# A change to a kernel

A Trainium2 kernel in raw Bass. Each change is traced through the code before it is run; then its result is given, and at the end why.

## The inputs

From the reference program:

~~~python
D_MODEL = 1024
BATCH = 1
SEQ = 2048
DEPTH = 2
N_META = 16
BLOCK = 128
ROPE_THETA = 10000.0
NORM_EPS = 1e-6
NEG_INF = -1e30
A_HEADS = 16
A_KV_HEADS = 2
A_HEAD_DIM = D_MODEL // A_HEADS
A_GROUP = A_HEADS // A_KV_HEADS
A_WINDOW = 128
A_Q_W = A_HEADS * A_HEAD_DIM
A_KV_W = A_KV_HEADS * A_HEAD_DIM
A_QKV = A_Q_W + 2 * A_KV_W
B_HEADS = 16
B_NOPE = 64
B_ROPE = 32
B_V = 64
B_Q_RANK = D_MODEL // 4
B_KV_RANK = D_MODEL // 8
B_IN = B_Q_RANK + B_KV_RANK + B_ROPE
N_GROUPS = 4
EXPERTS_PER_GROUP = 8
N_EXPERTS = N_GROUPS * EXPERTS_PER_GROUP
TOP_K = 2
D_EXPERT = D_MODEL // 4
MOE_BLOCK = 128
N_A_LAYERS = (DEPTH + 1) // 2
N_B_LAYERS = DEPTH // 2
kernel_name = "hybrid_swa_sink_mla_hier_moe_meta"
_drawn_inputs = setup_inputs
def setup_inputs(seed: int = 0) -> dict:
    key = jax.random.key(seed)
    ks = iter(jax.random.split(key, 32))
    f32 = jnp.float32
    def nrm(shape):
        return jax.random.normal(next(ks), shape, f32)
    def dense(shape, fan_in):
        return nrm(shape) * (fan_in ** -0.5)
    def gain(shape):
        return 1.0 + 0.02 * nrm(shape)
    return {
        "x": nrm((BATCH, SEQ, D_MODEL)),
        "meta_tokens": nrm((N_META, D_MODEL)),
        "attn_norm": gain((DEPTH, D_MODEL)),
        "ffn_norm": gain((DEPTH, D_MODEL)),
        "final_norm": gain((D_MODEL,)),
        "a_w_qkv": dense((N_A_LAYERS, D_MODEL, A_QKV), D_MODEL),
        "a_b_qkv": 0.02 * nrm((N_A_LAYERS, A_QKV)),
        "a_sinks": 0.5 * nrm((N_A_LAYERS, A_HEADS)),
        "a_w_o": dense((N_A_LAYERS, A_Q_W, D_MODEL), A_Q_W),
        "a_b_o": 0.02 * nrm((N_A_LAYERS, D_MODEL)),
        "b_w_in": dense((N_B_LAYERS, D_MODEL, B_IN), D_MODEL),
        "b_q_norm": gain((N_B_LAYERS, B_Q_RANK)),
        "b_kv_norm": gain((N_B_LAYERS, B_KV_RANK)),
        "b_w_uq": dense((N_B_LAYERS, B_Q_RANK, B_HEADS * (B_NOPE + B_ROPE)), B_Q_RANK),
        "b_w_ukv": dense((N_B_LAYERS, B_KV_RANK, B_HEADS * (B_NOPE + B_V)), B_KV_RANK),
        "b_w_o": dense((N_B_LAYERS, B_HEADS * B_V, D_MODEL), B_HEADS * B_V),
        "moe_w_group": dense((DEPTH, D_MODEL, N_GROUPS), D_MODEL),
        "moe_b_group": 0.01 * nrm((DEPTH, N_GROUPS)),
        "moe_w_router": dense((DEPTH, D_MODEL, N_EXPERTS), D_MODEL),
        "moe_b_router": 0.01 * nrm((DEPTH, N_EXPERTS)),
        "moe_w_gate": dense((DEPTH, N_EXPERTS, D_MODEL, D_EXPERT), D_MODEL),
        "moe_w_up": dense((DEPTH, N_EXPERTS, D_MODEL, D_EXPERT), D_MODEL),
        "moe_w_down": dense((DEPTH, N_EXPERTS, D_EXPERT, D_MODEL), D_EXPERT),
    }
def setup_inputs(seed=0):
    import zlib
    import numpy as np
    out = dict(_drawn_inputs(seed))
    spreads = {}
    factors = {'final_norm': 2.877,
     'a_sinks': 6.854,
     'b_q_norm': 5.696,
     'b_kv_norm': 6.176,
     'moe_b_group': 3.599}
    for name, (base, spread) in spreads.items():
        noise = np.random.default_rng([zlib.crc32(name.encode()), seed]).standard_normal(out[name].shape)
        drawn = base * np.exp(spread * noise) if base else spread * noise
        out[name] = __import__('jax').numpy.asarray(drawn.astype(out[name].dtype))
    for name, factor in factors.items():
        out[name] = (out[name] * factor).astype(out[name].dtype)
    return out
~~~

## The kernel

This version passes the check below. Parts that the changes do not touch are left out, as marked.

~~~python
import math
from contextlib import ExitStack
import concourse.bass as bass
import numpy as np
from concourse import mybir
F32 = mybir.dt.float32
F32R = mybir.dt.float32r
BF16 = mybir.dt.bfloat16
I32 = mybir.dt.int32
U32 = mybir.dt.uint32
ALU = mybir.AluOpType
ACT = mybir.ActivationFunctionType
AX = mybir.AxisListType
P = 128
D = 1024
DC = D // P
SEQ = 2048
META = 16
# ... lines 19 to 22 left out
HEADS, HD = 16, 64
QW, KVW = HEADS * HD, 2 * HD
QKV = QW + 2 * KVW
BAND = META + 2 * P
A_SCALE = HD ** -0.5
QR, KVR, ROPE = D // 4, D // 8, 32
B_IN = QR + KVR + ROPE
QD = HD + ROPE
# ... lines 31 to 35 left out
CAP = 160
# ... lines 37 to 41 left out
    def __init__(self, turn, c, unroll=2):
        self.turn, self.c, self.unroll = turn, c, unroll
    def back(self, k):
        return At(self.turn, self.c - k, self.unroll)
# ... lines 46 to 48 left out
    def live(self, total=NT):
        return self.turn is not None or 0 <= self.c < total
# ... lines 51 to 64 left out
    def count(self, per, more):
        return self.n * per + more
def over_steps(eng, first, last, loop_from, loop_to, body, unroll=2):
# ... lines 68 to 75 left out
class Space:
# ... lines 77 to 82 left out
    def sb(self, name, shape, dt=F32):
        return self.ctx.enter_context(self.nc.sbuf_tensor(f"{self.tag}_{name}", shape, dt))
    def ps(self, name, shape, dt=F32):
        return self.ctx.enter_context(self.nc.psum_tensor(f"{self.tag}_{name}", shape, dt))
    def sem(self, name):
        self.taken.append(self.nc.alloc_semaphore(f"{self.tag}_{name}"))
        return self.taken[-1]
    def sems(self, name, k):
        return [self.sem(f"{name}{i}") for i in range(k)]
# ... lines 92 to 99 left out
def attention_a(nc, io, dram):
    with ExitStack() as ctx:
# ... lines 102 to 105 left out
        GW = [512, 512, QKV - 1024]
        wst = s.sb("wst", [P, 2, QKV])
        w_hi, w_lo = s.sb("w_hi", [P, DC, QKV], F32R), s.sb("w_lo", [P, DC, QKV], F32R)
# ... lines 109 to 145 left out
        PRJ = s.ps("PRJ", [P, 512])
        S = s.ps("S", [P, 2, 2, 512])
# ... lines 148 to 159 left out
        x_high, x_split = s.sem("x_high"), s.sem("x_split")
# ... lines 161 to 174 left out
        flipped = s.sem("flipped")
# ... lines 176 to 180 left out
        def live(n):
            return 0 <= n < NT
# ... lines 183 to 186 left out
        with nc.Block() as block:
            @block.sync
            def _(sp):
# ... lines 190 to 220 left out
                for k in range(4):
                    for g in range(2):
                        at = META * (2 * k + g)
# ... lines 224 to 234 left out
            def _(pool):
# ... lines 236 to 249 left out
                def rope(n, lo, heads):
                    hi = lo + heads * HD
# ... lines 252 to 280 left out
            def _(act):
                def high(n, b):
# ... lines 283 to 328 left out
                for q in range(NP + 3):
                    n, k = divmod(q, PAIRS)
                    job(n, k)
                    if q < NP:
# ... lines 333 to 336 left out
                        if i == 0 and H >= 2:
                            act.wait_ge(flipped, 6 * (H - 2) + 6)
# ... lines 339 to 346 left out
                    if q % 4 == 2 and q >= 6:
                        H = (q - 6) // 4
                        act.wait_ge(flipped, 6 * H + 6)
                        if H >= 2:
                            act.wait_ge(o_ready, H - 1)
                        nc.scalar.copy(rb[:, H % 2, :], PT[:, 1, :]).then_inc(copied_act, 1)
                    u = q - 2
                    if 0 <= u < NP:
                        H, i = divmod(u, 4)
                        if i % 2:
                            act.wait_ge(flipped, flip_job(u) + 1)
                            if u >= 3:
                                act.wait_ge(summed, pv_count(u - 3))
                            nc.scalar.copy(pT[:, u % 3, :], PT[:, flip_job(u) % 2, :]).then_inc(copied_act, 1)
# ... lines 361 to 363 left out
            def _(dve):
                def low(n, b):
                    dve.wait_ge(x_high, 2 * n + 1 + b)
                    nc.vector.tensor_tensor(x_lo[:, 4 * b:4 * b + 4, :].rearrange("p c t -> p (c t)"), PRJ[:, :],
                                            x_hi[:, 4 * b:4 * b + 4, :].rearrange("p c t -> p (c t)").bitcast(F32), ALU.subtract).then_inc(x_split, 1)
                def add(n, g):
# ... lines 370 to 373 left out
                    to, r = slice(512 * g, 512 * g + min(GW[g], QW + KVW - 512 * g)), rstd[:, n % 2:n % 2 + 1]
# ... lines 375 to 387 left out
                def denominators(H):
                    dve.wait_ge(sink_exped, H + 1)
                    dve.wait_ge(exped, 4 * H + 4)
                    if H >= 2:
                        dve.wait_ge(flipped, 6 * (H - 2) + 6)
# ... lines 393 to 407 left out
                for c in range(DC):
                    dve.wait_ge(w_high, c + 1)
                    nc.vector.scalar_tensor_tensor(out=w_lo[:, c, :], in0=staged[c % NS], scalar=gcol[:, c:c + 1],
                                                   in1=w_hi[:, c, :].bitcast(F32), op0=ALU.mult, op1=ALU.subtract).then_inc(w_split, 1)
# ... lines 412 to 420 left out
                for q in range(NP + 4):
# ... lines 422 to 440 left out
                    if 0 <= u < NP:
                        H, i = divmod(u, 4)
                        if i % 2 == 0:
                            dve.wait_ge(flipped, flip_job(u) + 1)
# ... lines 445 to 447 left out
                        if i == 3:
                            dve.wait_ge(flipped, 6 * H + 5)
# ... lines 450 to 455 left out
            def _(pe):
# ... lines 457 to 469 left out
                def project(n, g):
# ... lines 471 to 476 left out
                    to, w = PRJ[:, 0:GW[g]], slice(512 * g, 512 * g + GW[g])
# ... lines 478 to 509 left out
                def spread(H):
# ... lines 511 to 516 left out
                    last.then_inc(flipped, 1)
# ... lines 518 to 520 left out
                for q in range(NP + 4):
# ... lines 522 to 537 left out
                    if 0 <= u < NP:
# ... lines 539 to 546 left out
                        last.then_inc(flipped, 1)
                        if i == 3:
                            pe.wait_ge(packed, H + 1)
                            pe.wait_ge(copied_dve, 3 * H + 2)
                            nc.tensor.transpose(PT[:, 0, 0:P], pmeta[:, H % 2, :], ident[:, :]).then_inc(flipped, 1)
# ... lines 552 to 574 left out
def project_and_route(nc, io, dram, keep, layer):
    with ExitStack() as ctx:
        s = Space(nc, ctx, f"pr{layer}")
        first = layer == 0
# ... lines 579 to 601 left out
        xT = s.sb("xT", [P, DC, P])
# ... lines 603 to 619 left out
        both = s.sb("both", [P, 2, EXPERTS], BF16)
# ... lines 621 to 633 left out
        w_in = s.sems("w_in", 4)
# ... lines 635 to 639 left out
        o_in = s.sems("o_in", 2)
        res_in = s.sems("res_in", 2)
# ... lines 642 to 660 left out
        scattered = s.sems("scattered", 2)
        h_out = s.sems("h_out", 2)
        xn_out = s.sems("xn_out", 2)
        with nc.Block() as block:
            @block.sync
            def _(sp):
                sp.dma_start(o[:, 0, :], dram["oT"][0:P, :]).then_inc(o_in[0], 16)
                for c in range(DC):
                    if c >= 4:
                        sp.wait_ge(w_split, c - 3)
                    if first:
                        for g in range(2):
                            at = QW // 2 * g + HD * c
                            sp.dma_start(wo[HD * g:HD * g + HD, c % 4, :], io["a_w_o"][0, at:at + HD, :]).then_inc(w_in[c % 4], 16)
# ... lines 675 to 761 left out
            def _(act):
# ... lines 763 to 771 left out
                for c in range(DC):
                    act.wait_ge(w_in[c % 4], 16 * (2 if first else 1) * (c // 4 + 1))
                    nc.scalar.copy(wo_hi[:, c, :], wo[:, c % 4, :]).then_inc(w_high, 1)
                def step(i):
# ... lines 776 to 784 left out
                    if j.live():
                        for b in range(2):
                            act.wait_ge(flipped_x, j.count(2, 1 + b))
                            nc.scalar.copy(xT[:, 4 * b:4 * b + 4, :].rearrange("p c t -> p (c t)"), TX[:, b, :]).then_inc(copied_x, 1)
# ... lines 789 to 797 left out
            def _(dve):
                def low_part(low, whole, high):
                    return nc.vector.tensor_tensor(low, whole, high.bitcast(F32), ALU.subtract)
# ... lines 801 to 806 left out
                for c in range(DC):
                    dve.wait_ge(w_high, c + 1)
                    low_part(wo_lo[:, c, :], wo[:, c % 4, :], wo_hi[:, c, :]).then_inc(w_split, 1)
# ... lines 810 to 959 left out
def experts(nc, io, dram, keep, layer):
    with ExitStack() as ctx:
# ... lines 962 to 976 left out
        xT = s.sb("xT", [P, 2, DC, CAP])
# ... lines 978 to 983 left out
        G = s.ps("G", [P, 2, 512])
        U = s.ps("U", [P, 2, 512])
        Y = s.ps("Y", [P, 2, 512])
        consts = s.sem("consts")
        held = s.sem("held")
        slot_in = s.sems("slot_in", 4)
        sources = s.sem("sources")
        listed = s.sem("listed")
        gu_in = s.sems("gu_in", 4)
        d_in = s.sems("d_in", 4)
        x_in = s.sems("x_in", 4)
        flipped = s.sem("flipped")
        x_act = s.sem("x_act")
        x_dve = s.sem("x_dve")
# ... lines 998 to 1004 left out
        y_out = s.sems("y_out", 2)
# ... lines 1006 to 1012 left out
        with nc.Block() as block:
# ... lines 1014 to 1044 left out
            def _(pool):
                def gather(e):
                    pool.wait_ge(sources, e.count(1, 1))
                    if e.after(4):
                        pool.wait_ge(flipped, e.back(4).count(3, 3))
# ... lines 1050 to 1074 left out
            def _(act):
                def step(e):
                    if e.live(EXPERTS):
                        act.wait_ge(flipped, e.count(3, 1))
                        nc.scalar.copy(xT[:, e.slot, 0:4, 0:P], T[:, e.c % 2, :].rearrange("p (c t) -> p c t", t=P)).then_inc(x_act, 1)
                        act.wait_ge(flipped, e.count(3, 3))
                        nc.scalar.copy(xT[:, e.slot, :, P:CAP].rearrange("p (j k) t -> p k j t", k=DC // QN),
                                       T[:, e.c % 2, 0:P * DC // QN].rearrange("p (k j t) -> p k j t", j=QN, t=REST)).then_inc(x_act, 1)
                    f, g = e.back(1), e.back(2)
                    if g.live(EXPERTS):
# ... lines 1085 to 1087 left out
                        nc.scalar.copy(wd_hi[:, :, :].rearrange("p c f -> p (c f)"), wd[:, g.slot4, :, :].rearrange("p c f -> p (c f)")).then_inc(d_high, 1)
# ... lines 1089 to 1093 left out
                    if g.live(EXPERTS):
# ... lines 1095 to 1097 left out
                        nc.scalar.copy(y[:, g.slot, 0:512], Y[:, g.c % 2, :]).then_inc(y_act, 1)
                        act.wait_ge(downed, g.count(3, 3))
                        nc.scalar.copy(yr[:, g.slot, :], Y[:, g.c % 2, 0:QD4]).then_inc(y_act, 1)
                over_steps(act, 0, 2 + EXPERTS, 4, EXPERTS, step, unroll=4)
            @block.vector
            def _(dve):
                def low_part(low, whole, high):
                    return nc.vector.tensor_tensor(low, whole, high.bitcast(F32), ALU.subtract)
# ... lines 1106 to 1119 left out
                def step(e):
                    if e.c == 0 and e.turn is None:
# ... lines 1122 to 1126 left out
                    if e.live(EXPERTS):
                        dve.wait_ge(flipped, e.count(3, 2))
                        nc.vector.tensor_copy(xT[:, e.slot, 4:8, 0:P], T[:, (1 + e.c) % 2, :].rearrange("p (c t) -> p c t", t=P)).then_inc(x_dve, 1)
                    f, g = e.back(1), e.back(2)
                    if g.live(EXPERTS):
                        dve.wait_ge(d_high, g.count(1, 1))
                        low_part(wd_lo[:, :, :].rearrange("p c f -> p (c f)"), wd[:, g.slot4, :, :].rearrange("p c f -> p (c f)"),
# ... lines 1134 to 1136 left out
                    if f.live(EXPERTS):
# ... lines 1138 to 1145 left out
                        low_part(h_lo[:, f.slot, :, :], h[:, f.slot, :, 0:P], h_hi[:, f.slot, :, :]).then_inc(h_ready, 1)
# ... lines 1147 to 1153 left out
            def _(pe):
                pe.wait_ge(consts, 32)
                def step(e):
                    if e.live(EXPERTS):
                        pe.wait_ge(x_in[e.slot4], (e.uses4 + 1) * 32)
                        for b in range(2):
                            if b == 0 and e.after(1):
                                pe.wait_ge(x_dve, e.count(1, 0))
                            if b == 1 and e.after(1):
                                pe.wait_ge(x_act, e.count(2, 0))
                            for c in range(4 * b, 4 * b + 4):
                                last = nc.tensor.transpose(T[:, (b + e.c) % 2, P * (c % 4):P * (c % 4) + P], x[:, e.slot4, P * c:P * c + P], ident[:, :])
                            last.then_inc(flipped, 1)
                        pe.wait_ge(x_act, e.count(2, 1))
                        for k in range(DC // QN):
                            last = nc.tensor.transpose(T[:, e.c % 2, P * k:P * k + P], xr[:, e.slot4, P * k:P * k + P], ident[:, :])
                        last.then_inc(flipped, 1)
                    f = e.back(1)
                    if f.live(EXPERTS):
                        pe.wait_ge(gu_in[f.slot4], (f.uses4 + 1) * 32)
                        pe.wait_ge(x_act, f.count(2, 2))
                        pe.wait_ge(x_dve, f.count(1, 1))
                        if f.after(2):
                            pe.wait_ge(h_ready, f.back(2).count(1, 1))
                        for w, out in ((wg, G), (wu, U)):
                            for k in range(FC):
                                for c in range(DC):
                                    last = nc.tensor.matmul(out[:, f.slot, CAP * k:CAP * k + CAP], w[:, f.slot4, c, P * k:P * k + P], xT[:, f.slot, c, :],
# ... lines 1182 to 1184 left out
                    if g.live(EXPERTS):
                        pe.wait_ge(d_split, g.count(1, 1))
                        pe.wait_ge(h_ready, g.count(1, 1))
                        for b in range(2):
                            if g.after(1):
                                pe.wait_ge(y_act if b else y_dve, g.count(2 if b else 1, 0))
                            for k in range(FC):
                                hi, lo = h_hi[:, g.slot, k, :], h_lo[:, g.slot, k, :]
                                w = slice(512 * b, 512 * b + 512)
                                to = Y[:, (b + g.c) % 2, :]
                                nc.tensor.matmul(to, hi, wd_hi[:, k, w], start=(k == 0), stop=False)
                                nc.tensor.matmul(to, hi, wd_lo[:, k, w], start=False, stop=False)
                                last = nc.tensor.matmul(to, lo, wd_hi[:, k, w], start=False, stop=(k == FC - 1))
# ... lines 1198 to 1205 left out
def combine_and_project_b(nc, io, dram, keep):
    with ExitStack() as ctx:
        s = Space(nc, ctx, "pb")
        win = s.sb("win", [P, DC, B_IN])
# ... lines 1210 to 1215 stand in the diff
        ident = s.sb("ident", [P, P])
        half = s.sb("half", [P, 2])
        h = s.sb("h", [P, 2, D])
        y = s.sb("y", [P, 2, 2, D])
        cs = s.sb("cs", [P, 4, 2 * ROPE])
        hsq = s.sb("hsq", [P, D])
# ... lines 1222 to 1235 stand in the diff
        qT = s.sb("qT", [QD, 2, HEADS, P])
# ... lines 1237 to 1243 stand in the diff
        summed = s.sem("summed")
        squared = s.sem("squared")
# ... lines 1246 to 1252 stand in the diff
        crstd_ready = s.sem("crstd_ready")
        cn_ready = s.sem("cn_ready")
        kpe_ready = s.sem("kpe_ready")
        cflipped = s.sem("cflipped")
        cT_ready = s.sem("cT_ready")
        kp = s.sem("kp")
        vp = s.sem("vp")
# ... lines 1260 to 1264 left out
        h_out, k_out, v_out, q_out = (s.sems(n, 2) for n in ("h_out", "k_out", "v_out", "q_out"))
        def columns(i):
            if i.turn is None:
                return slice(0, META) if i.c == 0 else slice(META + (i.c - 1) * P, META + i.c * P)
            return bass.ds(i.n * P - (P - META), P)
        with nc.Block() as block:
            @block.sync
            def _(sp):
# ... lines 1273 to 1279 left out
                    if i.after(4):
                        sp.wait_ge(roped, i.back(4).count(1, 1))
                    sp.dma_start(cs[:, i.slot4, :], rows(io["cs_b"], i)).then_inc(cs_in[i.slot4], 16)
                load(At(None, 0))
# ... lines 1284 to 1290 stand in the diff
                ukv = io["b_w_ukv"][0].rearrange("p (h a d) -> p h a d", a=2, d=HD)
                sp.dma_start(wuk[:, :].rearrange("p (h d) -> p h d", d=HD), ukv[:, :, 0, :]).then_inc(ups_in, 16)
                sp.dma_start(wuv[:, :].rearrange("p (h d) -> p h d", d=HD), ukv[:, :, 1, :]).then_inc(ups_in, 16)
                sp.dma_start(wuq[:, :, :], io["b_w_uq"][0].rearrange("(c p) n -> p c n", p=P)).then_inc(ups_in, 16)
                def step(i):
# ... lines 1296 to 1299 left out
                    if j.live():
                        sp.wait_ge(k_act, j.count(1, 1))
                        sp.wait_ge(k_dve, j.count(1, 1))
                        n = META if (j.turn is None and j.c == 0) else P
# ... lines 1304 to 1306 left out
                        sp.wait_ge(cT_ready, j.count(1, 1))
# ... lines 1308 to 1329 left out
            def _(pool):
# ... lines 1331 to 1343 left out
                def step(i):
                    k = i.back(2)
                    if k.live():
                        pool.wait_ge(q_act, k.count(2, 2))
                        pool.wait_ge(q_dve, k.count(1, 1))
                        x = q[:, k.slot, :].rearrange("p (h d) -> p h d", d=QD)[:, :, HD:QD]
                        rope(x, qrot[:, :, :], x, k, HEADS)
# ... lines 1351 to 1359 left out
                    if i.live():
                        pool.wait_ge(csquared, i.count(1, 1))
                        pool.sem_inc(held, 1)
                        for a, n in ((0, QR), (1, KVR)):
# ... lines 1364 to 1367 left out
                        if i.after(2):
                            pool.wait_ge(cflipped, i.back(2).count(1, 1))
                        rope(c[:, i.slot, QR + KVR:B_IN].rearrange("p (a d) -> p a d", a=1), krot[:, :].rearrange("p (a d) -> p a d", a=1),
                             kpe[:, i.slot, :].rearrange("p (a d) -> p a d", a=1), i, 1)
                        pool.drain().then_inc(kpe_ready, 1)
# ... lines 1373 to 1383 stand in the diff
                            act.wait_ge(k_out[j.slot], j.uses * 48)
                        nc.scalar.copy(kT[:, j.slot, 0:4, :].rearrange("p c t -> p (c t)"), B[:, 4, :]).then_inc(k_act, 1)
                        act.wait_ge(vp, j.count(2, 1))
                        if j.after(2):
                            act.wait_ge(v_out[j.slot], j.uses * 16)
                        nc.scalar.copy(v[:, j.slot, 0:512], B[:, 6, :]).then_inc(v_act, 1)
                    h_next = i.back(-1)
                    if h_next.live():
# ... lines 1392 to 1397 stand in the diff
                            act.wait_ge(cn_ready, i.back(2).count(1, 1))
                            act.wait_ge(kpe_ready, i.back(2).count(1, 1))
                        nc.scalar.copy(c[:, i.slot, :], B[:, 2, 0:B_IN]).then_inc(c_ready, 1)
                        act.drain()
                        nc.scalar.activation(hsq[:, 0:QR], c[:, i.slot, 0:QR], ACT.Square, accum_out=cssq[:, i.slot, 0:1])
                        nc.scalar.activation(hsq[:, QR:QR + KVR], c[:, i.slot, QR:QR + KVR], ACT.Square, accum_out=cssq[:, i.slot, 1:2])
                        act.drain().then_inc(csquared, 1)
                    k = i.back(2)
                    if k.live():
                        for a in (0, 2):
# ... lines 1408 to 1410 left out
                            nc.scalar.copy(qT[:, k.slot, 4 * a:4 * a + 4, :].rearrange("p c t -> p (c t)"), B[0:QD, 4 + a, :]).then_inc(qT_act, 1)
                    if j.live():
                        for a in (0, 2):
                            act.wait_ge(qp, j.count(3, a + 1))
                            nc.scalar.copy(q[:, j.slot, 512 * a:512 * a + 512], B[:, a, :]).then_inc(q_act, 1)
                over_steps(act, -1, 2 + NT, 4, NT - 1, step, unroll=4)
            @block.vector
            def _(dve):
                dve.wait_ge(gain_in, 16)
                def normalise(i):
# ... lines 1421 to 1428 left out
                    dve.drain().then_inc(summed, 1)
                    dve.wait_ge(rstd_ready, i.count(1, 1))
                    if i.after(1):
# ... lines 1432 to 1449 stand in the diff
                        dve.wait_ge(vp, j.count(2, 2))
                        if j.after(2):
                            dve.wait_ge(v_out[j.slot], j.uses * 16)
# ... lines 1453 to 1458 stand in the diff
                            dve.wait_ge(qflipped, k.count(4, a + 1))
                            if a == 1 and k.after(2):
                                dve.wait_ge(q_out[k.slot], k.uses * 16)
                            nc.vector.tensor_copy(qT[:, k.slot, 4 * a:4 * a + 4, :].rearrange("p c t -> p (c t)"), B[0:QD, 4 + a, :]).then_inc(qT_dve, 1)
                    if i.live():
                        if i.turn is None and i.c == 0:
                            dve.wait_ge(norms_in, 32)
                        dve.wait_ge(crstd_ready, i.count(1, 1))
                        if i.after(2):
                            dve.wait_ge(cflipped, i.back(2).count(1, 1))
                        nc.vector.scalar_tensor_tensor(out=cn[:, i.slot, 0:QR], in0=c[:, i.slot, 0:QR], scalar=crstd[:, i.slot, 0:1],
                                                       in1=gq[:, :], op0=ALU.mult, op1=ALU.mult)
                        nc.vector.scalar_tensor_tensor(out=cn[:, i.slot, QR:QR + KVR], in0=c[:, i.slot, QR:QR + KVR], scalar=crstd[:, i.slot, 1:2],
                                                       in1=gkv[:, :], op0=ALU.mult, op1=ALU.mult)
                        dve.drain().then_inc(cn_ready, 1)
                    if j.live():
                        dve.wait_ge(qp, j.count(3, 2))
                        nc.vector.tensor_copy(q[:, j.slot, 512:D], B[:, 1, :]).then_inc(q_dve, 1)
                over_steps(dve, -1, 2 + NT, 4, NT - 1, step, unroll=4)
# ... lines 1478 to 1483 stand in the diff
                        pe.wait_ge(xn_ready, i.count(1, 1))
                        for b in range(2):
                            if i.after(2):
                                pe.wait_ge(q_dve if b else q_act, k.count(1 if b else 2, 1))
                            for cc in range(4 * b, 4 * b + 4):
                                last = nc.tensor.transpose(B[:, b, P * (cc % 4):P * (cc % 4) + P], xn[:, P * cc:P * cc + P], ident[:, :])
# ... lines 1490 to 1517 stand in the diff
                        for a in range(4):
                            if j.live():
                                pe.wait_ge((k_act, k_dve, v_act, v_dve)[a], j.count(1, 1))
                            else:
                                pe.wait_ge((qT_act, qT_dve)[a % 2], k.back(1).count(2, 1 + a // 2))
                            for hh in range(4):
                                n = 4 * a + hh
                                last = nc.tensor.transpose(B[0:QD, 4 + a, P * hh:P * hh + P], q[:, k.slot, QD * n:QD * n + QD], ident[:, :])
                            last.then_inc(qflipped, 1)
# ... lines 1527 to 1543 stand in the diff
                over_steps(pe, 0, 2 + NT, 4, NT - 1, step, unroll=4)
def attention_b(nc, io, dram):
    PAIRS = HEADS // 2
    CK = 4
# ... lines 1548 to 1573 left out
    for U in range(-1, NU):
        while taken < len(scans) and taken < (12 if U < 0 else min(2 * U + 44, 4 * U + 18)):
# ... lines 1576 to 1578 left out
            if taken == len(scans) or scans[taken][:2] != scan[:2]:
                p, g = scan[:2]
                at = work[U] if U < 0 else work[U + 1]
                at.append(("reduce", p, g))
                if g == 0:
                    at.append(("shift", p, NG, 0))
                at += [("shift", p, g, h) for h in range(2)]
# ... lines 1586 to 1597 left out
    with ExitStack() as ctx:
# ... lines 1599 to 1604 left out
        q_hi, q_lo = s.sb("q_hi", [QD + 1, 2, 2, ROWS], F32R), s.sb("q_lo", [QD, 2, 2, ROWS], F32R)
        k_hi, k_lo = s.sb("k_hi", [QD + 1, 2, 2, KEYS], F32R), s.sb("k_lo", [QD, 2, 2, KEYS], F32R)
# ... lines 1607 to 1615 left out
        S = s.ps("S", [P, 2, 2, 512])
# ... lines 1617 to 1620 left out
        raw_in = s.sems("raw_in", 2)
        v_in = s.sems("v_in", 2)
        high, low = s.sem("high"), s.sem("low")
# ... lines 1624 to 1632 left out
        o_out = s.sems("o_out", 2)
# ... lines 1634 to 1645 left out
        def split_piece(p, i):
            g, kind, h = i // 4, i // 2 % 2, i % 2
            if kind == 0:
                cols = slice(P * (4 * g + 1) if g else 0, P * (4 * g + 5))
                return q_hi[0:QD, p % 2, h, cols], q_lo[0:QD, p % 2, h, cols]
            cols = slice(META + 512 * g if g else 0, META + 512 * (g + 1))
            r = QD if p < 2 else HD
            return k_hi[0:r, p % 2, h, cols], k_lo[0:r, p % 2, h, cols]
        with nc.Block() as block:
            @block.sync
            def _(sp):
                def load(p):
# ... lines 1658 to 1660 left out
                    for h in range(2):
                        sp.dma_start(k_lo[0:HD, b, h, :].bitcast(F32), dram["kT"][2 * p + h]).then_inc(raw_in[b], 16)
                        if p < 2:
                            sp.dma_start(k_lo[HD:QD, b, h, :].bitcast(F32), dram["kpeT"]).then_inc(raw_in[b], 16)
# ... lines 1665 to 1677 left out
                for U in range(-1, NU + 8):
                    if U >= PU and U % PU == 0 and U // PU + 1 < PAIRS:
                        load(U // PU + 1)
                    for kind, p, *at in work[U]:
                        if kind == "divide":
                            g = at[0]
# ... lines 1684 to 1693 left out
            def _(pool):
# ... lines 1695 to 1697 left out
                for b in range(2):
                    for h in range(2):
                        nc.gpsimd.memset(k_hi[QD:QD + 1, b, h, :].bitcast(F32), 1.0)
                pool.drain().then_inc(cleared, 1)
                def lower(p, i):
                    hi, lo = split_piece(p, i)
                    pool.wait_ge(high, 16 * p + i + 1)
                    nc.gpsimd.tensor_tensor(lo, lo.bitcast(F32), hi.bitcast(F32), ALU.subtract).then_inc(low, 1)
                    pool.drain()
                def add(U):
# ... lines 1708 to 1710 left out
                    to = acc[0:r, G, :, 512 - n:512]
                    if U == opens[p, g]:
# ... lines 1713 to 1715 left out
                        nc.gpsimd.tensor_copy(to, pT[0:r, U % RING, :, 0:n]).then_inc(added_pool, 1)
                    else:
                        nc.gpsimd.tensor_tensor(to, to, pT[0:r, U % RING, :, 0:n], ALU.add).then_inc(added_pool, 1)
# ... lines 1719 to 1737 left out
            def _(act):
                def raise_(p, i):
                    hi, lo = split_piece(p, i)
                    act.wait_ge(raw_in[p % 2], raw_count(p))
                    nc.scalar.copy(hi, lo.bitcast(F32)).then_inc(high, 1)
# ... lines 1743 to 1763 left out
            def _(dve):
# ... lines 1765 to 1787 left out
                def divide(j, p, g):
                    G = NG * p + g
# ... lines 1790 to 1804 left out
                def add(U):
# ... lines 1806 to 1808 left out
                    to = acc2[:, G, :, 512 - n:512]
                    if U == opens[p, g] + 1:
                        if NG * p + g >= 2:
                            dve.wait_ge(merged, NG * p + g - 1)
                        nc.vector.tensor_copy(to, pT[:, U % RING, :, 0:n]).then_inc(added_dve, 1)
                    else:
                        dve.drain()
                        nc.vector.tensor_tensor(to, to, pT[:, U % RING, :, 0:n], ALU.add).then_inc(added_dve, 1)
# ... lines 1817 to 1832 left out
            def _(pe):
                pe.wait_ge(consts, 16 * 4)
                pe.wait_ge(cleared, 1)
                def score(U):
                    p, g, b = units[U]
                    n, at = width(U), P * first_tile(U)
                    kb = slice(META + P * (b - 1), META + P * b) if b else slice(0, P)
                    if U == opens[p, g]:
                        pe.wait_ge(low, 16 * p + 4 * (g % NG + 1))
# ... lines 1842 to 1845 left out
                    for h in range(2):
                        to, qs = S[:, U % 2, h, 0:n], slice(at, at + n)
# ... lines 1848 to 1856 left out
                def scan(j, p, g, h, t, c):
                    lo, n = chunks_of(t)[c]
                    pe.wait_ge(high, 16 * p + 4 * (g + 1))
# ... lines 1860 to 1874 left out
                def divide(j, p, g):
                    G = NG * p + g
# ... lines 1877 to 1920 left out
    def count(at):
        return nc.values_load(counts[0:1, at], min_val=0, max_val=2 * KEYS)
# ... lines 1923 to 1929 left out
def expert_block(nc, io, dram, layer, e, start):
    with ExitStack() as ctx:
# ... lines 1932 to 1938 left out
        xT = s.sb("xT", [P, DC, P])
# ... lines 1940 to 1943 left out
        G = s.ps("G", [P, 512])
        U = s.ps("U", [P, 512])
        Y = s.ps("Y", [P, 2, 512])
        ident_in, slot_in, gu_in, d_in, x_in = (s.sem(n) for n in ("ident_in", "slot_in", "gu_in", "d_in", "x_in"))
        flipped, copied, gated, silued, h_ready, downed, y_ready, y_out = (
            s.sem(n) for n in ("flipped", "copied", "gated", "silued", "h_ready", "downed", "y_ready", "y_out"))
        def of_expert(t):
            return t[bass.ds(e, 1)].rearrange("a p n -> (a p) n")
        with nc.Block() as block:
            @block.sync
            def _(sp):
                sp.dma_start(slot[:, :], dram["slot"][bass.ds(start, P), :]).then_inc(slot_in, 16)
                sp.dma_start(ident[:, :], io["ident"]).then_inc(ident_in, 16)
# ... lines 1957 to 1970 left out
            def _(act):
                for b in range(2):
                    act.wait_ge(flipped, b + 1)
                    nc.scalar.copy(xT[:, 4 * b:4 * b + 4, :].rearrange("p c t -> p (c t)"), T[:, b, :]).then_inc(copied, 1)
# ... lines 1975 to 1977 left out
                nc.scalar.copy(y[:, 0:512], Y[:, 0, :]).then_inc(y_ready, 1)
# ... lines 1979 to 1986 left out
            def _(pe):
                pe.wait_ge(ident_in, 16)
                pe.wait_ge(x_in, 16)
                for b in range(2):
# ... lines 1991 to 1993 left out
                    last.then_inc(flipped, 1)
# ... lines 1995 to 2008 left out
def finish(nc, io, dram, keep, out):
    with ExitStack() as ctx:
# ... lines 2011 to 2020 left out
        h_in = s.sems("h_in", 4)
        y_in = s.sems("y_in", 4)
# ... lines 2023 to 2027 left out
        xn_out = s.sems("xn_out", 2)
# ... lines 2029 to 2167 left out
    io = {k[3:]: nc.dram_tensor(k, a.shape, mybir.dt.from_np(a.dtype), kind="ExternalInput").ap() for k, a in arrays.items()}
# ... lines 2169 to 2172 left out
~~~

## The check

Each version is built for the chip and then run in the instruction-level simulator with its race detector on. The run must end, and the outputs must be finite and agree with the reference within bounds. A version can fail by a data race, a semaphore race, a deadlock, NaN or inf, wrong values, a read of memory that it has not written, or a refusal by the build. The simulator fills memory that was never written with NaN and refuses most reads of bytes that still belong to an earlier tile. The race detector takes semaphore waits and drains, with what follows from them, as order. Queue order serves between TensorE's matmuls and transposes, except in the row-tile case below; on another engine it does not order a compute instruction's write after an earlier compute instruction's read, whatever the distance. It also counts as data races, when nothing orders them, two engines on one PSUM bank and 32-partition quadrant, reads included; two matmuls from different row tiles of one tiling mode into one bank and quadrant; and two Pool instructions in which different Q7 cores both read or both write the same 16 partitions, the cores being counted from each operand's start partition. A wait on an engine's compute instruction covers its earlier compute instructions. Most reads of SBUF or PSUM bytes last written under another tensor's name are refused, padding included.

## Change 1, to the kernel above

~~~diff
--- before.py
+++ after.py
@@ -1210,6 +1210,9 @@
         wuq = s.sb("wuq", [P, QR // P, HEADS * QD])
         wuk = s.sb("wuk", [P, HEADS * HD])
         wuv = s.sb("wuv", [P, HEADS * HD])
+        win_hi, win_lo = s.sb("win_hi", [P, DC, B_IN], F32R), s.sb("win_lo", [P, DC, B_IN], F32R)
+        wuq_hi, wuq_lo = s.sb("wuq_hi", [P, QR // P, HEADS * QD], F32R), s.sb("wuq_lo", [P, QR // P, HEADS * QD], F32R)
+        wuv_hi, wuv_lo = s.sb("wuv_hi", [P, HEADS * HD], F32R), s.sb("wuv_lo", [P, HEADS * HD], F32R)
         gain = s.sb("gain", [P, D])
         gq = s.sb("gq", [P, QR])
         gkv = s.sb("gkv", [P, KVR])
@@ -1222,14 +1225,15 @@
         ssq = s.sb("ssq", [P, 2])
         rstd = s.sb("rstd", [P, 2])
         xn = s.sb("xn", [P, D])
-        xT = s.sb("xT", [P, DC, P])
+        xT_hi, xT_lo = s.sb("xT_hi", [P, DC, P], F32R), s.sb("xT_lo", [P, DC, P], F32R)
         c = s.sb("c", [P, 2, B_IN])
         cssq = s.sb("cssq", [P, 2, 2])
         crstd = s.sb("crstd", [P, 2, 2])
         cn = s.sb("cn", [P, 2, QR + KVR])
         kpe = s.sb("kpe", [P, 2, ROPE])
         krot = s.sb("krot", [P, ROPE])
-        cT = s.sb("cT", [P, 3, P])
+        cT_hi, cT_lo = s.sb("cT_hi", [P, 3, P], F32R), s.sb("cT_lo", [P, 3, P], F32R)
+        ckT = s.sb("ckT", [P, P])
         kpeT = s.sb("kpeT", [ROPE, 2, P])
         q = s.sb("q", [P, 2, HEADS * QD])
         qrot = s.sb("qrot", [P, HEADS, ROPE])
@@ -1237,7 +1241,8 @@
         kT = s.sb("kT", [P, 2, DC, P])
         v = s.sb("v", [P, 2, HEADS * HD])
         B = s.ps("B", [P, 8, 512])
-        gain_in, norms_in, ident_in, win_in, ups_in = (s.sem(n) for n in ("gain_in", "norms_in", "ident_in", "win_in", "ups_in"))
+        gain_in, norms_in, ident_in, ups_in = (s.sem(n) for n in ("gain_in", "norms_in", "ident_in", "ups_in"))
+        win_in = s.sems("win_in", 2)
         held = s.sem("held")
         passed = s.sem("passed")
         h_in, y_in, cs_in = s.sems("h_in", 2), s.sems("y_in", 2), s.sems("cs_in", 4)
@@ -1246,7 +1251,9 @@
         rstd_ready = s.sem("rstd_ready")
         xn_ready = s.sem("xn_ready")
         flipped = s.sem("flipped")
-        x_act, x_dve = s.sem("x_act"), s.sem("x_dve")
+        x_high, x_low = s.sem("x_high"), s.sem("x_low")
+        win_high, win_low, ups_high, ups_low = (s.sem(n) for n in ("win_high", "win_low", "ups_high", "ups_low"))
+        c_high, c_low = s.sem("c_high"), s.sem("c_low")
         latent = s.sem("latent")
         c_ready = s.sem("c_ready")
         csquared = s.sem("csquared")
@@ -1284,7 +1291,7 @@
                 sp.dma_start(gain[:, :], bcast(io["attn_norm"][1, :], D)).then_inc(gain_in, 16)
                 sp.dma_start(ident[:, :], io["ident"]).then_inc(ident_in, 16)
                 for cc in range(0, DC, 4):
-                    sp.dma_start(win[:, cc:cc + 4, :], io["b_w_in"][0].rearrange("(c p) n -> p c n", p=P)[:, cc:cc + 4, :]).then_inc(win_in, 16)
+                    sp.dma_start(win[:, cc:cc + 4, :], io["b_w_in"][0].rearrange("(c p) n -> p c n", p=P)[:, cc:cc + 4, :]).then_inc(win_in[cc // 4], 16)
                 sp.dma_start(gq[:, :], bcast(io["b_q_norm"][0, :], QR)).then_inc(norms_in, 16)
                 sp.dma_start(gkv[:, :], bcast(io["b_kv_norm"][0, :], KVR)).then_inc(norms_in, 16)
                 load(At(None, 1))
@@ -1373,11 +1380,27 @@
                 over_steps(pool, -1, 2 + NT, 4, NT - 1, step, unroll=4)
             @block.scalar
             def _(act):
+                def raise_win():
+                    for w in range(2):
+                        act.wait_ge(win_in[w], 16)
+                        nc.scalar.copy(win_hi[:, 4 * w:4 * w + 4, :].rearrange("p c n -> p (c n)"),
+                                       win[:, 4 * w:4 * w + 4, :].rearrange("p c n -> p (c n)")).then_inc(win_high, 1)
+                def raise_ups():
+                    act.wait_ge(ups_in, 48)
+                    nc.scalar.copy(wuv_hi[:, :], wuv[:, :]).then_inc(ups_high, 1)
+                    for cc in range(2):
+                        nc.scalar.copy(wuq_hi[:, cc, :], wuq[:, cc, :]).then_inc(ups_high, 1)
                 def step(i):
+                    j = i.back(1)
+                    if j.live():
+                        act.wait_ge(cflipped, j.count(1, 1))
+                        nc.scalar.copy(cT_hi[:, :, :].rearrange("p c t -> p (c t)"), B[:, 3, 0:3 * P]).then_inc(c_high, 1)
                     if i.live():
-                        act.wait_ge(flipped, i.count(2, 1))
-                        nc.scalar.copy(xT[:, 0:4, :].rearrange("p c t -> p (c t)"), B[:, 0, :]).then_inc(x_act, 1)
-                    j = i.back(1)
+                        for b in range(2):
+                            act.wait_ge(flipped, i.count(2, 1 + b))
+                            nc.scalar.copy(xT_hi[:, 4 * b:4 * b + 4, :].rearrange("p c t -> p (c t)"), B[:, b, :]).then_inc(x_high, 1)
+                        if i.turn is None and i.c == 0:
+                            raise_win()
                     if j.live():
                         act.wait_ge(kp, j.count(2, 1))
                         if j.after(2):
@@ -1392,6 +1415,8 @@
                         act.wait_ge(summed, h_next.count(1, 1))
                         nc.scalar.activation(hsq[:, :], h[:, h_next.slot, :], ACT.Square, accum_out=ssq[:, h_next.slot:h_next.slot + 1])
                         act.drain().then_inc(squared, 1)
+                    if i.turn is None and i.c == 0:
+                        raise_ups()
                     if i.live():
                         act.wait_ge(latent, i.count(1, 1))
                         if i.after(2):
@@ -1432,18 +1457,38 @@
                         dve.wait_ge(flipped, i.back(1).count(2, 2))
                     nc.vector.scalar_tensor_tensor(out=xn[:, :], in0=h[:, i.slot, :], scalar=rstd[:, i.slot:i.slot + 1],
                                                    in1=gain[:, :], op0=ALU.mult, op1=ALU.mult).then_inc(xn_ready, 1)
+                def low_part(low, whole, high):
+                    return nc.vector.tensor_tensor(low, whole, high.bitcast(F32), ALU.subtract)
+                def lower_win():
+                    for w in range(2):
+                        dve.wait_ge(win_high, w + 1)
+                        low_part(win_lo[:, 4 * w:4 * w + 4, :].rearrange("p c n -> p (c n)"), win[:, 4 * w:4 * w + 4, :].rearrange("p c n -> p (c n)"),
+                                 win_hi[:, 4 * w:4 * w + 4, :].rearrange("p c n -> p (c n)")).then_inc(win_low, 1)
+                def lower_ups():
+                    dve.wait_ge(ups_high, 1)
+                    low_part(wuv_lo[:, :], wuv[:, :], wuv_hi[:, :]).then_inc(ups_low, 1)
+                    for cc in range(2):
+                        dve.wait_ge(ups_high, 2 + cc)
+                        low_part(wuq_lo[:, cc, :], wuq[:, cc, :], wuq_hi[:, cc, :]).then_inc(ups_low, 1)
                 def step(i):
                     j = i.back(1)
                     if j.live():
                         dve.wait_ge(cflipped, j.count(1, 1))
-                        nc.vector.tensor_copy(cT[:, :, :].rearrange("p c t -> p (c t)"), B[:, 3, 0:3 * P])
+                        nc.vector.tensor_copy(ckT[:, :], B[:, 3, 2 * P:3 * P])
                         if j.after(2):
                             dve.wait_ge(k_out[j.slot], j.uses * 48)
                         nc.vector.tensor_copy(kpeT[:, j.slot, :], B[0:ROPE, 3, 3 * P:4 * P])
                         dve.drain().then_inc(cT_ready, 1)
+                        dve.wait_ge(c_high, j.count(1, 1))
+                        low_part(cT_lo[:, :, :].rearrange("p c t -> p (c t)"), B[:, 3, 0:3 * P],
+                                 cT_hi[:, :, :].rearrange("p c t -> p (c t)")).then_inc(c_low, 1)
                     if i.live():
-                        dve.wait_ge(flipped, i.count(2, 2))
-                        nc.vector.tensor_copy(xT[:, 4:8, :].rearrange("p c t -> p (c t)"), B[:, 1, :]).then_inc(x_dve, 1)
+                        for b in range(2):
+                            dve.wait_ge(x_high, i.count(2, 1 + b))
+                            low_part(xT_lo[:, 4 * b:4 * b + 4, :].rearrange("p c t -> p (c t)"), B[:, b, :],
+                                     xT_hi[:, 4 * b:4 * b + 4, :].rearrange("p c t -> p (c t)")).then_inc(x_low, 1)
+                        if i.turn is None and i.c == 0:
+                            lower_win()
                     if j.live():
                         dve.wait_ge(kp, j.count(2, 2))
                         nc.vector.tensor_copy(kT[:, j.slot, 4:8, :].rearrange("p c t -> p (c t)"), B[:, 5, :]).then_inc(k_dve, 1)
@@ -1453,6 +1498,8 @@
                         nc.vector.tensor_copy(v[:, j.slot, 512:D], B[:, 7, :]).then_inc(v_dve, 1)
                     if i.back(-1).live():
                         normalise(i.back(-1))
+                    if i.turn is None and i.c == 0:
+                        lower_ups()
                     k = i.back(2)
                     if k.live():
                         for a in (1, 3):
@@ -1478,6 +1525,10 @@
             @block.tensor
             def _(pe):
                 pe.wait_ge(ident_in, 16)
+                def three(to, hi, lo, w_hi, w_lo, first, end):
+                    nc.tensor.matmul(to, hi, w_hi, start=first, stop=False)
+                    nc.tensor.matmul(to, hi, w_lo, start=False, stop=False)
+                    return nc.tensor.matmul(to, lo, w_hi, start=False, stop=end)
                 def step(i):
                     j, k = i.back(1), i.back(2)
                     if i.live():
@@ -1490,28 +1541,29 @@
                             last.then_inc(flipped, 1)
                     if j.live():
                         if j.turn is None and j.c == 0:
-                            pe.wait_ge(ups_in, 48)
+                            pe.wait_ge(ups_low, 3)
                         pe.wait_ge(cT_ready, j.count(1, 1))
                         for b in range(2):
                             if j.after(2):
                                 pe.wait_ge(qT_dve if b else qT_act, j.back(2).count(2, 1))
                             for cc in range(4):
                                 at = P * (4 * b + cc)
-                                last = nc.tensor.matmul(B[:, 4 + b, P * cc:P * cc + P], wuk[:, at:at + P], cT[:, 2, :], start=True, stop=True)
+                                last = nc.tensor.matmul(B[:, 4 + b, P * cc:P * cc + P], wuk[:, at:at + P], ckT[:, :], start=True, stop=True)
                             last.then_inc(kp, 1)
+                        pe.wait_ge(c_low, j.count(1, 1))
                         for b in range(2):
                             if j.after(2):
                                 pe.wait_ge(qT_dve if b else qT_act, j.back(2).count(2, 2))
-                            nc.tensor.matmul(B[:, 6 + b, :], cT[:, 2, :], wuv[:, 512 * b:512 * b + 512], start=True, stop=True).then_inc(vp, 1)
+                            w = slice(512 * b, 512 * b + 512)
+                            three(B[:, 6 + b, :], cT_hi[:, 2, :], cT_lo[:, 2, :], wuv_hi[:, w], wuv_lo[:, w], True, True).then_inc(vp, 1)
                     if i.live():
                         if i.turn is None and i.c == 0:
-                            pe.wait_ge(win_in, 32)
-                        pe.wait_ge(x_act, i.count(1, 1))
-                        pe.wait_ge(x_dve, i.count(1, 1))
+                            pe.wait_ge(win_low, 2)
+                        pe.wait_ge(x_low, i.count(2, 2))
                         if i.after(2):
                             pe.wait_ge(q_act, k.count(2, 2))
                         for cc in range(DC):
-                            last = nc.tensor.matmul(B[:, 2, 0:B_IN], xT[:, cc, :], win[:, cc, :], start=(cc == 0), stop=(cc == DC - 1))
+                            last = three(B[:, 2, 0:B_IN], xT_hi[:, cc, :], xT_lo[:, cc, :], win_hi[:, cc, :], win_lo[:, cc, :], cc == 0, cc == DC - 1)
                         last.then_inc(latent, 1)
                     if k.live():
                         pe.wait_ge(roped, k.count(1, 1))
@@ -1527,17 +1579,18 @@
                     if j.live():
                         for b in range(3):
                             if i.live():
-                                pe.wait_ge((x_act, x_dve, c_ready)[b], i.count(1, 1))
+                                pe.wait_ge(c_ready if b == 2 else x_low, i.count(1, 1) if b == 2 else i.count(2, 1 + b))
                             else:
                                 pe.wait_ge(q_dve if b == 1 else q_act, j.back(1).count(1, 1) if b == 1 else j.back(1).count(2, 1 + b // 2))
                             for cc in range(2):
-                                last = nc.tensor.matmul(B[:, b, :], cT[:, cc, :], wuq[:, cc, 512 * b:512 * b + 512], start=(cc == 0), stop=(cc == 1))
+                                w = slice(512 * b, 512 * b + 512)
+                                last = three(B[:, b, :], cT_hi[:, cc, :], cT_lo[:, cc, :], wuq_hi[:, cc, w], wuq_lo[:, cc, w], cc == 0, cc == 1)
                             last.then_inc(qp, 1)
                     if i.live():
                         pe.wait_ge(cn_ready, i.count(1, 1))
                         pe.wait_ge(kpe_ready, i.count(1, 1))
                         if i.after(1):
-                            pe.wait_ge(cT_ready, j.count(1, 1))
+                            pe.wait_ge(c_low, j.count(1, 1))
                         for cc in range(3):
                             nc.tensor.transpose(B[:, 3, P * cc:P * cc + P], cn[:, i.slot, P * cc:P * cc + P], ident[:, :])
                         nc.tensor.transpose(B[0:ROPE, 3, 3 * P:4 * P], kpe[:, i.slot, :], ident[:, :]).then_inc(cflipped, 1)
~~~

### Trace

1. The diff, in order.
 - Hunk 1: adds F32R pairs `win_hi/lo`, `wuq_hi/lo`, `wuv_hi/lo`.
 - Hunk 2: `xT` and `cT` become F32R pairs; adds plain `ckT`.
 - Hunks 3 and 4: `win_in` becomes two semaphores; `x_act`/`x_dve` become `x_high`/`x_low`; adds `win_high/low`, `ups_high/low`, `c_high/low`.
 - Hunk 5 (SP): the two `win` DMAs each use `win_in[cc // 4]`.
 - Hunks 6 and 7 (ACT): `raise_win`, `raise_ups`; a copy of bank 3 into `cT_hi`; copies of banks 0 and 1 into `xT_hi`.
 - Hunks 8 and 9 (DVE): `low_part`, `lower_win`, `lower_ups`; copies bank 3 into `ckT` and `kpeT`; subtractions into `cT_lo` and `xT_lo`.
 - Hunks 10 to 12 (PE): `three`; new waits `ups_low`, `c_low`, `win_low`, `x_low`; three matmuls in place of one on banks 0-2, 6 and 7.

2. Space, bytes per partition. B_IN = 416. `win` 13312, `wuq` 12288, `wuk` and `wuv` 8192: 33792. The new weight pairs add 26624 + 24576 + 8192, giving 93184. `gain`, `gq`, `gkv`, `ident`, `half` add 6152: 99336. `h`, `y`, `cs`, `hsq` add 29696: 129032. `ssq`, `rstd`, `xn`, `xT` pair add 12304: 141336. `c`, `cssq`, `crstd`, `cn`, `kpe`, `krot` add 6816: 148152. `cT` pair, `ckT`, `kpeT` add 4608: 152760. `q`, `qrot`, `qT`, `kT`, `v` add 47104: 199864. The Trainium skill's SBUF page gives about 208 KiB usable, 212992. About 13 KB remain; whatever `keep` holds is not printed.

3. Operand legality. Are the new operands allowed? ACT writes the F32R hi parts into SBUF. DVE subtracts with at most one PSUM input (`B[:, 3, ...]` or `B[:, b, :]`), the other being SBUF `high.bitcast(F32)`. Matmul outputs are 512 or 416 fp32 columns, inside one bank. Each matmul pairs F32R with F32R, and `wuk` with `ckT` pairs F32 with F32. No fault shows here.

4. Weights, first trip. `win_in[0]` and `win_in[1]` each reach 16 from one DMA, and `raise_win` waits for 16 on each. `win_high` goes 1, 2; `lower_win` waits for 1, 2 and raises `win_low` to 2; PE waits for 2 before latent 0. `ups_in` reaches 48 from three DMAs and ACT waits for all 48. `ups_high` goes 1 (wuv), 2, 3 (wuq); DVE waits for 1, 2, 3; `ups_low` reaches 3 and PE waits for 3 at j = 0. `wuk` is read by PE directly: its DMA is inside the 48, inherited through ACT, DVE and `ups_low`. Every weight byte is written before it is read.

5. Can the startup steps deadlock? At step 0 ACT does x_high 1, 2 after flipped 1, 2, then `raise_win`, then waits `summed` for tile 1. DVE at step 0 does x_low 1, 2, `lower_win`, then `normalise(1)`, which raises `summed`. DVE then waits through `rstd_ready` on ACT's square, which follows `summed` only. `flipped` is already 2 for the `xn` overwrite. Afterwards ACT runs `raise_ups` and DVE `lower_ups`; ACT needs only the DMAs. PE waits on `win_low` and `x_low`, both raised before `normalise(1)`. No cycle appears in the printed lines.

6. `xT_hi`/`xT_lo`, single buffered. At a middle trip, tile 5, ACT writes `xT_hi` half 0 after flipped 11. PE issues that transpose after latent 4, and the wait covers PE's earlier instructions, so the old matmul reads are finished. DVE's read of old `xT_hi` raised x_low to 10, which PE waited for before latent 4. The new low write follows x_high 11. Ordered.

7. Banks 0 and 1. For each half DVE waits `x_high` at i.count(2, 1 + b), so ACT's read of bank b is over before DVE reads it. PE's query projection for tile 4 overwrites bank 0 after x_low 11 and bank 1 after x_low 12; bank 2 waits `c_ready` 6. In the final step with j live and i not live, the waits go to `q_act` and `q_dve` of the previous tile. These banks are never touched by two engines at once.

8. Bank 3, first trip, tile 0. PE writes columns 0 to 383 over all partitions, and columns 384 to 511 on partitions 0-31, then raises `cflipped` to 1. At step 1 ACT's first lines are `act.wait_ge(cflipped, j.count(1, 1))` and `nc.scalar.copy(cT_hi..., B[:, 3, 0:3 * P])`, raising `c_high` to 1. DVE's first lines at the same step are `dve.wait_ge(cflipped, j.count(1, 1))` and `nc.vector.tensor_copy(ckT[:, :], B[:, 3, 2 * P:3 * P])`, then the `kpeT` copy from `B[0:ROPE, 3, ...]` and a drain raising `cT_ready`. Only after these comes `dve.wait_ge(c_high, j.count(1, 1))`.

9. Does anything order ACT's read of bank 3 against DVE's `ckT` read? ACT does not wait on `cT_ready`, and its next DVE-dependent waits stand after the copy. DVE's `c_high` wait stands after the `ckT` and `kpeT` reads. Before them both engines release on the same `cflipped` value of 1. For j = 0, `j.after(2)` does not hold, so even the `k_out` wait is absent, and it would not concern ACT anyway. The end-of-step-0 waits (`crstd_ready` on DVE, `latent` on ACT) precede `cflipped` and give no order between the two reads. Both reads cover partitions 0-127, hence all four quadrants of bank 3.

10. Does read against read matter? The Trainium skill's PSUM page states that ScalarE and VectorE reads on one bank and quadrant at once collide, and must be kept apart by bank and quadrant, whatever the columns. The check counts such reads too. The same pair recurs for tile 1 with `cflipped` 2, a middle tile 8 with 9, and the last, tile 16 when NT is 17, with 17. The later `cT_lo` subtraction is ordered by `c_high`; the two copies ahead of it are not.

11. Remaining bank 3 lifetimes. PE's next transposes wait `c_low` for tile j, which follows both engines' reads. `cT_hi` and `ckT` are rewritten after `cflipped` for the next tile, which PE raises after its last `cT_hi`, `cT_lo` and `ckT` matmuls. `kp` reads `ckT` after `cT_ready`. `vp` and `qp` read the pair after `c_low`. These close.

12. Values. `three` computes hi·hi + hi·lo + lo·hi with start only on the first and stop on the last, in separate banks 0, 1, 2, 6 and 7. The key projection stays in F32 through `ckT`. Accuracy should hold.

13. Forecast: the space, weights, x split and semaphore values hold in the printed lines. The fault met first is at step 1: ACT's `cT_hi` copy and DVE's `ckT` and `kpeT` copies use bank 3 in shared quadrants with only the common `cflipped` before them. No schedule supplies the missing order, so the race detector should report a PSUM bank conflict.

Verdict before the run: it fails with a data race (chance of passing: 4 in 100).

### Result

The version failed with a data race.

~~~text
PsumBankConflict: PSUM bank conflict (core 0): Activation READ(pb_B) and the earlier DVE READ(pb_B) both use PSUM bank 3, partitions 0-31, and nothing orders them: the earlier instruction is DVE instruction #1855 and engine Activation is only synchronized with DVE instructions through #1853.
Prior Instruction I-12620 : DVE TensorCopy out=[dt.float32@pb_kpeT_set:[[256, 32], [1, 128]]] in=[dt.float32@pb_B_set+1920:[[4096, 32], [1, 128]]] 
Current Instruction I-12197 : ACT TensorCopy wait:S[pb_cflipped]>=1 out=[dt.float32r@pb_cT_hi_set:[[384, 128], [1, 384]]] in=[dt.float32@pb_B_set+1536:[[4096, 128], [1, 384]]]  update:S[pb_c_high]++1
~~~

## Trying a fix

Step 9 found this: ACT's `cT_hi` read, waiting `cflipped` >= 1, meets DVE #1855, the `kpeT` read at offset 1920, in bank 3, partitions 0-31, with ACT synchronized only through #1853. The `c_high` wait must precede both DVE copies; no other printed bank repeats the slip.

~~~diff
--- before.py
+++ after.py
@@ -1475,4 +1475,5 @@
                     if j.live():
                         dve.wait_ge(cflipped, j.count(1, 1))
+                        dve.wait_ge(c_high, j.count(1, 1))
                         nc.vector.tensor_copy(ckT[:, :], B[:, 3, 2 * P:3 * P])
                         if j.after(2):
@@ -1480,5 +1481,4 @@
                         nc.vector.tensor_copy(kpeT[:, j.slot, :], B[0:ROPE, 3, 3 * P:4 * P])
                         dve.drain().then_inc(cT_ready, 1)
-                        dve.wait_ge(c_high, j.count(1, 1))
                         low_part(cT_lo[:, :, :].rearrange("p c t -> p (c t)"), B[:, 3, 0:3 * P],
                                  cT_hi[:, :, :].rearrange("p c t -> p (c t)")).then_inc(c_low, 1)
~~~

ACT's bank 3 read raises `c_high` before any DVE read of that tile, and PE's next transposes still wait for `c_low`, which follows them all. Counts and space stay as they were. ACT's copy needs only `cflipped` and its previous step, so the earlier wait should make no cycle. The remaining risk is accuracy or a second fault in left-out lines that the first race hid. Chance of passing: 88 in 100.

The patched version passed the check.

The pass shows no race, deadlock or value fault in the simulator run; the patched version was not run on a chip. The patch cures the fault. It gives up the overlap of the two engines' bank 3 reads, and `cT_ready`, so the key projection, now follows `c_high`. "The `c_high` wait must precede both DVE copies" is too strong: ACT waiting on `cT_ready` before its copy would order the reads too.

## Why change 1 failed

The deciding rule is in the Trainium skill's PSUM page: two engines may not use one bank and quadrant unordered, reads included. Before the change DVE alone evacuated bank 3, so `cflipped` was order enough. That page measured ScalarE-read with VectorE-read raising `PSUM_COLLISION` and returning wrong data when they overlap, so on a chip the results can be wrong; this kernel was not run there.

The trace in hindsight. The forecast was right. Steps 8 to 10 decided it, and they hold. The `ckT` copy of step 9 is an equally unordered partner of ACT's copy. The byte sum of step 2 recounts to 199864, but its margin rested on left-out `keep`; the build and the pass of the patched version show that space sufficed. Step 3 is inexact: the key projection through `ckT` writes 128 columns per matmul, not 512 or 416, and still stays inside one bank. In the simulator that pass also bears out what steps 5, 11 and 12 say about deadlock, bank 3 lifetimes and accuracy. The tile 16 case of step 10 is conditional on the unprinted NT.

To carry over. When a change gives a second engine a read of a PSUM bank and quadrant that another engine already evacuates, check that one engine's reads are ordered after the other's; a shared wait on the PE's signal alone does not order them, even for reads of different columns.
